# Gate rows of the adaptive modulation: broadcast sums through an all-ones matmul, with the bias preloaded by DMA

A Trainium2 kernel in raw Bass, reviewed for correctness before it was run.

## The reference

~~~python
import math
import jax, jax.numpy as jnp
from jax import lax
import numpy as np
D_MODEL = 1024
BATCH = 1
SEQ = 512
DEPTH = 1
CHUNK = 64
EPS = 1e-6
MIX_WIDTH = D_MODEL
POOL_WIDTH = MIX_WIDTH // 2
POOL_WINDOWS = (2, 4, 8, 16)
N_POOL_GROUPS = len(POOL_WINDOWS)
POOL_GROUP = POOL_WIDTH // N_POOL_GROUPS
ATTN_WIDTH = MIX_WIDTH - POOL_WIDTH
HEAD_DIM = 64
N_HEADS = ATTN_WIDTH // HEAD_DIM
IDX_HEADS = 8
IDX_DIM = 64
TOPK_MAX = 256
Q_BLOCK = 128
PEER_HEADS = 8
PEER_KEYS = 128
PEER_EXPERTS = PEER_KEYS * PEER_KEYS
PEER_QDIM = 256
PEER_TOPK = 16
PEER_BLOCK = 128
NEG = -1e30
IN_SIZES = (POOL_WIDTH, ATTN_WIDTH, ATTN_WIDTH, ATTN_WIDTH, IDX_HEADS * IDX_DIM, IDX_DIM, IDX_HEADS)
IN_WIDTH = sum(IN_SIZES)
IN_SPLITS = tuple(int(s) for s in np.cumsum(IN_SIZES)[:-1])
kernel_name = "hymba_pool_dsa_peer_block"
def rms_norm(x, g):
    xf = x.astype(jnp.float32)
    y = xf * lax.rsqrt(jnp.mean(xf * xf, axis=-1, keepdims=True) + EPS)
    return (y * g.astype(jnp.float32)).astype(x.dtype)
def alibi_slopes(n_heads):
    h = jnp.arange(1, n_heads + 1, dtype=jnp.float32)
    return jnp.exp2(-8.0 * h / n_heads)
def pool_mixer(u, pool_w, pool_scale, pool_out_g):
    B, S, _ = u.shape
    uf = u.astype(jnp.float32)
    cs = jnp.cumsum(uf, axis=1)
    t = jnp.arange(S)
    parts = []
    for gi, win in enumerate(POOL_WINDOWS):
        lo, hi = gi * POOL_GROUP, (gi + 1) * POOL_GROUP
        cg = cs[..., lo:hi]
        prev = jnp.pad(cg, ((0, 0), (win, 0), (0, 0)))[:, :S]
        cnt = jnp.minimum(t + 1, win).astype(jnp.float32)[None, :, None]
        parts.append((cg - prev) / cnt - uf[..., lo:hi])
    pooled = jnp.stack(parts, axis=2).astype(u.dtype)
    mixed = jnp.einsum('bsgc,gcd->bsgd', pooled, pool_w).reshape(B, S, POOL_WIDTH)
    return rms_norm(mixed * pool_scale, pool_out_g)
def sparse_attention(q, k, v, qi, ki, wi, slopes):
    B, S = q.shape[0], q.shape[1]
    topk = min(TOPK_MAX, S // 4)
    s_chunk = jnp.arange(S) // CHUNK
    scale = HEAD_DIM ** -0.5
    def block(j):
        start = j * Q_BLOCK
        qb = lax.dynamic_slice_in_dim(q, start, Q_BLOCK, axis=1)
        qib = lax.dynamic_slice_in_dim(qi, start, Q_BLOCK, axis=1)
        wib = lax.dynamic_slice_in_dim(wi, start, Q_BLOCK, axis=1)
        t = start + jnp.arange(Q_BLOCK)
        t_chunk = t // CHUNK
        dots = jnp.einsum('bqhd,bsd->bqhs', qib, ki).astype(jnp.float32) * (IDX_DIM ** -0.5)
        score = jnp.einsum('bqh,bqhs->bqs', wib.astype(jnp.float32), jax.nn.relu(dots))
        admissible = s_chunk[None, :] <= t_chunk[:, None]
        score = jnp.where(admissible[None], score, NEG)
        _, sel = lax.top_k(score, topk)
        valid = (sel // CHUNK) <= t_chunk[None, :, None]
        kg = jax.vmap(lambda kb, ib: kb[ib])(k, sel)
        vg = jax.vmap(lambda vb, ib: vb[ib])(v, sel)
        logits = jnp.einsum('bqhd,bqkhd->bqhk', qb, kg).astype(jnp.float32) * scale
        dist = jnp.abs(t[None, :, None] - sel).astype(jnp.float32)
        logits = logits - slopes[None, None, :, None] * dist[:, :, None, :]
        logits = jnp.where(valid[:, :, None, :], logits, NEG)
        p = jax.nn.softmax(logits, axis=-1).astype(v.dtype)
        return jnp.einsum('bqhk,bqkhd->bqhd', p, vg)
    outs = lax.map(block, jnp.arange(S // Q_BLOCK))
    return jnp.swapaxes(outs, 0, 1).reshape(B, S, N_HEADS, HEAD_DIM)
def peer_ffn(h, wq, sub_keys, u_tab, v_tab):
    B, S, D = h.shape
    hb = h.reshape((B * S) // PEER_BLOCK, PEER_BLOCK, D)
    half = PEER_QDIM // 2
    def block(xb):
        q = (xb @ wq).reshape(PEER_BLOCK, PEER_HEADS, 2, half)
        s = jnp.einsum('thpd,hpnd->thpn', q, sub_keys).astype(jnp.float32)
        s1, i1 = lax.top_k(s[:, :, 0], PEER_TOPK)
        s2, i2 = lax.top_k(s[:, :, 1], PEER_TOPK)
        cand = (s1[..., :, None] + s2[..., None, :]).reshape(PEER_BLOCK, PEER_HEADS, PEER_TOPK * PEER_TOPK)
        cand_id = (i1[..., :, None] * PEER_KEYS + i2[..., None, :]).reshape(PEER_BLOCK, PEER_HEADS, PEER_TOPK * PEER_TOPK)
        top_s, pos = lax.top_k(cand, PEER_TOPK)
        eid = jnp.take_along_axis(cand_id, pos, axis=-1)
        g = jax.nn.softmax(top_s, axis=-1)
        ug = u_tab[eid]
        a = jax.nn.gelu(jnp.einsum('td,thkd->thk', xb, ug).astype(jnp.float32), approximate=False)
        vg = v_tab[eid]
        return jnp.einsum('thk,thkd->td', (g * a).astype(xb.dtype), vg)
    return lax.map(block, hb).reshape(B, S, D)
def setup_inputs(seed: int = 0) -> dict:
    key = jax.random.key(seed)
    ks = jax.random.split(key, 18)
    f32 = jnp.float32
    L = DEPTH
    D = D_MODEL
    def nrm(k, shape, std):
        return std * jax.random.normal(k, shape, f32)
    def gain(k, shape):
        return 1.0 + 0.1 * jax.random.normal(k, shape, f32)
    return {
        "x": jax.random.normal(ks[0], (BATCH, SEQ, D), f32),
        "c": jax.random.normal(ks[1], (BATCH, D), f32),
        "ada_w": nrm(ks[2], (L, D, 6 * D), 0.5 * D ** -0.5),
        "ada_b": nrm(ks[3], (L, 6 * D), 0.02),
        "norm1_g": gain(ks[4], (L, D)),
        "w_in": nrm(ks[5], (L, D, IN_WIDTH), D ** -0.5),
        "pool_w": nrm(ks[6], (L, N_POOL_GROUPS, POOL_GROUP, POOL_GROUP), POOL_GROUP ** -0.5),
        "pool_scale": gain(ks[7], (L, POOL_WIDTH)),
        "pool_out_g": gain(ks[8], (L, POOL_WIDTH)),
        "q_norm_g": gain(ks[9], (L, HEAD_DIM)),
        "k_norm_g": gain(ks[10], (L, HEAD_DIM)),
        "attn_out_g": gain(ks[11], (L, N_HEADS, HEAD_DIM)),
        "w_out": nrm(ks[12], (L, MIX_WIDTH, D), MIX_WIDTH ** -0.5),
        "norm2_g": gain(ks[13], (L, D)),
        "peer_wq": nrm(ks[14], (L, D, PEER_HEADS * PEER_QDIM), D ** -0.5),
        "peer_subkeys": nrm(ks[15], (L, PEER_HEADS, 2, PEER_KEYS, PEER_QDIM // 2), (PEER_QDIM // 2) ** -0.5),
        "peer_u": nrm(ks[16], (L, PEER_EXPERTS, D), D ** -0.5),
        "peer_v": nrm(ks[17], (L, PEER_EXPERTS, D), PEER_HEADS ** -0.5),
    }
def reference(x, c, ada_w, ada_b, norm1_g, w_in, pool_w, pool_scale, pool_out_g,
              q_norm_g, k_norm_g, attn_out_g, w_out, norm2_g, peer_wq, peer_subkeys,
              peer_u, peer_v):
    B, S, D = x.shape
    slopes = alibi_slopes(N_HEADS)
    cond = jax.nn.silu(c)
    for l in range(DEPTH):
        mod = (cond @ ada_w[l] + ada_b[l])[:, None, :]
        sh1, sc1, g1, sh2, sc2, g2 = jnp.split(mod, 6, axis=-1)
        h = rms_norm(x, norm1_g[l]) * (1 + sc1) + sh1
        proj = h @ w_in[l]
        u, q, k, v, qi, ki, wi = jnp.split(proj, IN_SPLITS, axis=-1)
        pool_out = pool_mixer(u, pool_w[l], pool_scale[l], pool_out_g[l])
        q = rms_norm(q.reshape(B, S, N_HEADS, HEAD_DIM), q_norm_g[l])
        k = rms_norm(k.reshape(B, S, N_HEADS, HEAD_DIM), k_norm_g[l])
        v = v.reshape(B, S, N_HEADS, HEAD_DIM)
        qi = qi.reshape(B, S, IDX_HEADS, IDX_DIM)
        wi = wi * (IDX_HEADS ** -0.5)
        attn = sparse_attention(q, k, v, qi, ki, wi, slopes)
        attn_out = rms_norm(attn, attn_out_g[l]).reshape(B, S, ATTN_WIDTH)
        mixed = jnp.concatenate([pool_out, attn_out], axis=-1) @ w_out[l]
        x = x + g1 * mixed
        h2 = rms_norm(x, norm2_g[l]) * (1 + sc2) + sh2
        x = x + g2 * peer_ffn(h2, peer_wq[l], peer_subkeys[l], peer_u[l], peer_v[l])
    return x
_drawn_inputs = setup_inputs
def setup_inputs(seed=0):
    import zlib
    import numpy as np
    out = dict(_drawn_inputs(seed))
    spreads = {}
    factors = {'pool_out_g': 2.667, 'q_norm_g': 4.266, 'k_norm_g': 4.186, 'norm2_g': 2.742}
    for name, (base, spread) in spreads.items():
        noise = np.random.default_rng([zlib.crc32(name.encode()), seed]).standard_normal(out[name].shape)
        drawn = base * np.exp(spread * noise) if base else spread * noise
        out[name] = __import__('jax').numpy.asarray(drawn.astype(out[name].dtype))
    for name, factor in factors.items():
        out[name] = (out[name] * factor).astype(out[name].dtype)
    return out
~~~

## The kernel before

This version passed the check below.

Parts that the change does not touch are left out, as marked.

~~~python
from contextlib import ExitStack
import numpy as np
import concourse.bass as bass
from concourse import mybir
ALU = mybir.AluOpType
ACT = mybir.ActivationFunctionType
F32 = mybir.dt.float32
U32 = mybir.dt.uint32
AX_X = mybir.AxisListType.X
P = 128
D = 1024
KT = D // P
SEQ = 512
NT = SEQ // P
HEADS = 8
HD = 64
TOPK = 128
WIN = (2, 4, 8, 16)
EPS = 1e-6
MASKED = 1e30
TAKEN = -3e38
PH = 8
PK = 16
SLOTS = PH * PK
NB = 4
ITEM = [(ch, j) for ch in "uqk" for j in range(NT)] + [("ki", 0), ("wi", 0)] + [("v", j) for j in range(NT)]
ITEMS = len(ITEM)
AT_COLUMN = {"u": 0, "q": 512, "k": 1024, "v": 1536, "qi": 2048, "ki": 2560}
R_C, R_ADAB, R_N1, R_N2, R_OG, R_QG, R_KG, NROWS = 0, 8, 56, 64, 72, 80, 81, 82
C_ID, C_DIST, C_IOTA, C_HK, NCST = 0, 128, 640, 656, 672
IDX, TOP, ATT, END, PEER, PIECES = 0, 10, 27, 39, 50, 71
ATT_TURN, X2, XN2, H2_TURN, H2_MOD, H2_BACK = END + 2, END + 6, END + 7, END + 8, END + 9, END + 10
OUT_PROJ = (END, END + 1, END + 4, END + 5)
SPLIT = PEER + 9
QI_BEHIND = {X2: (0,), PEER + 7: (1, 2, 3)}
WEIGHT = [5] * TOP + [8] * (ATT - TOP) + [10] * (END - ATT) + [14] * (PEER - END) + [16] * (PIECES - PEER)
def constants():
# ... lines 38 to 45 left out
    for g, w in enumerate(WIN):
# ... lines 47 to 50 left out
        for n, m in enumerate((first, later, before)):
            at = NCST + (n * 4 + g) * P
            out[:, at:at + P] = m
    return out.astype(np.float32)
def hymba_block(nc, x, c, ada_w, ada_b, norm1_g, w_in, pool_w, pool_scale, pool_out_g, q_norm_g,
                k_norm_g, attn_out_g, w_out, norm2_g, peer_wq, peer_subkeys, peer_u, peer_v, const,
                out):
    spill = nc.dram_tensor("spill", (NT, 3, P, SEQ), F32).ap()
    x2_dram = nc.dram_tensor("x2_dram", (SEQ, D), F32).ap()
    with ExitStack() as ctx:
        def sb(name, shape, dt=F32):
            return ctx.enter_context(nc.sbuf_tensor(name, shape, dt))
        def bank(name):
            return ctx.enter_context(nc.psum_tensor(name, [P, 512], F32))
        def sem(name):
            return ctx.enter_context(nc.semaphore(name))
# ... lines 67 to 74 left out
        tile_in = sb("tile_in", [P, 3, SEQ])
        front = sb("front", [P, 4, D])
        attT = sb("attT", [P, 512])
        gate2 = sb("gate2", [P, D])
        fin = sb("fin", [P, D])
        cst = sb("cst", [P, NCST])
        bias = sb("bias", [P, 512])
        score = sb("score", [P, 512])
        lg = sb("lg", [P, 2, 512])
        pr = sb("pr", [P, 2, 512])
        prT = sb("prT", [P, 2, 512])
        cols = sb("cols", [P, 96])
        modc = sb("modc", [P, 64])
        small = sb("small", [P, 128])
        topv = sb("topv", [P, 64])
        topi = sb("topi", [P, 64], U32)
        topf = sb("topf", [P, 64])
        wk = sb("wk", [P, 512])
        cval = sb("cval", [P, SLOTS])
        cpos = sb("cpos", [P, 32], U32)
        cpart = sb("cpart", [P, 2, 32], U32)
        csel = sb("csel", [P, 2, 32])
        eid = sb("eid", [P, 2, SLOTS], U32)
        gates = sb("gates", [P, 2, SLOTS])
        dots = sb("dots", [P, 2, PK])
# ... lines 100 to 102 left out
        A = [bank("A0"), bank("A1")]
        T = [bank("T0"), bank("T1")]
        B = [bank("B0"), bank("B1")]
        acc = [bank("acc0"), bank("acc1")]
        ident = cst[:, C_ID:C_ID + P]
        xt = front[:, 0, :]
        h2T = front[:, 3, :]
# ... lines 110 to 120 left out
        prm = room[:, 14336:14464]
        partial = room[:, 14464:15488].rearrange("p (b n) -> p b n", b=2)
        modcol = acc[1][:, 128:176]
        chunks = [ring[:, 0:4, :], front[:, :, :]]
        chunks = [a.rearrange("p a n -> p (a n)") for a in chunks] + [room[:, 4096:8192]]
        chunks = [a.rearrange("p (k n) -> p k n", k=KT) for a in chunks]
        chunks.append(fin[:, :].rearrange("p (k n) -> p k n", k=KT))
        chunks.append(room[:, 8192:12288].rearrange("p (k n) -> p k n", k=KT))
        square = pr
        normed = prT
        pooled_sb = lg[:, 0, :]
        pool_n = lg[:, 1, :]
        gate1 = [wk[:, :], attT[:, :]]
        ones = sb("ones", [P, 1])
        scol = modc[:, 0:8]
        a1, b1, a2, b2 = (modc[:, 8 + 8 * n:16 + 8 * n] for n in range(4))
        g1c, g2c, ecol = modc[:, 40:48], modc[:, 48:56], modc[:, 56:64]
        ss8, var8, y8, t8 = (small[:, 8 * n:8 * n + 8] for n in range(4))
        m8, mn8, rs8, rr8 = (small[:, 32 + 8 * n:40 + 8 * n] for n in range(4))
        ssx, gsum, grec = small[:, 64:68], small[:, 72:80], small[:, 80:88]
        sspool = small[:, 68:72]
        rows_in = sem("rows_in")
        cst_in = sem("cst_in")
        x_in = [sem(f"x_in{j}") for j in range(NT)]
        chunk_in = [sem(f"chunk_in{b}") for b in range(5)]
        pool_in = sem("pool_in")
        sk_in = sem("sk_in")
        wout_in = sem("wout_in")
        wq_in = [sem(f"wq_in{g}") for g in range(4)]
# ... lines 150 to 162 left out
        scol_ready = sem("scol_ready")
        mod_taken = sem("mod_taken")
        xss_ready = sem("xss_ready")
        xn_ready = sem("xn_ready")
# ... lines 167 to 172 left out
        partial_ready = [sem(f"partial_ready{b}") for b in range(2)]
        modcol_ready = sem("modcol_ready")
        poolw_ready = sem("poolw_ready")
        pooled = sem("pooled")
        pooled_taken = sem("pooled_taken")
        mixed = sem("mixed")
        mixed_squared = sem("mixed_squared")
        mixed_taken = sem("mixed_taken")
        qi_done = sem("qi_done")
        qi_taken = sem("qi_taken")
        gains_in = sem("gains_in")
        wout_gated = sem("wout_gated")
        gate1_there = sem("gate1_there")
        row_ready = sem("row_ready")
        row_taken = sem("row_taken")
        gate2_taken = sem("gate2_taken")
        dotted = sem("dotted")
        relu_done = sem("relu_done")
        relu_used = sem("relu_used")
        logits = sem("logits")
        biased = sem("biased")
        expd = sem("expd")
        probT = sem("probT")
        probT_taken = sem("probT_taken")
        pv_done = sem("pv_done")
        att_read = sem("att_read")
        att_ready = sem("att_ready")
        attT_ready = sem("attT_ready")
# ... lines 201 to 222 left out
        dve_step = sem("dve_step")
        act_step = sem("act_step")
        pool_step = sem("pool_step")
        stream = [("ada", 0, 2), ("ada", 1, 0), ("ada", 2, 1), ("ada", 3, 2), ("in", "u", 0), ("in", "q", 1),
                  ("ada", 4, 2), ("in", "ki", 3), ("ada", 5, 2), ("in", "k", 0), ("ada", 6, 2), ("ada", 7, 2),
                  ("in", "v", 1), ("ada", 8, 2), ("ada", 9, 0), ("ada", 10, 2), ("ada", 11, 2), ("in", "qi", 4)]
        in_buffer = {b: [(kind, m) for kind, m, o in stream if o == b] for b in range(5)}
        at_stream = {(kind, m): (b, in_buffer[b].index((kind, m)) + 1) for kind, m, b in stream}
        BY_POOL = (6, 7, 8)
        DVE_ADA_AT = {0: 4, 1: 5, 12: 9, 13: 10, 14: 11}
        ADA_AT = {2: 4, 3: 5, 8: 6, 10: 7, 12: 8, 13: 9, 15: 10, 16: 11}
        GAINS_AT = 6
        GATE1_AT = 4
        MODS_AT = 16
        ROWS_AT = (5, 6, 17, 18)
        TURN_X = 2 * NT
        def item(i):
            return ITEM[i]
        def items_until(ch):
            return max(i for i in range(ITEMS) if item(i)[0] == ("wi" if ch == "ki" else ch)) + 1
        def chunk_loaded(eng, kind, m):
            b, count = at_stream[kind, m]
            eng.wait_ge(chunk_in[b], 16 * count)
            return chunks[b]
        def partial_made(eng, a):
            eng.wait_ge(partial_ready[a % 2], a // 2 + 1)
        def is_turned(i):
# ... lines 250 to 281 left out
        SLAB = {"q": 0, "pool": 2}
        TURNS = TURN_X + len(turn_plan)
# ... lines 284 to 298 left out
        def _(sp):
            rows = [(R_C, c.rearrange("a (r n) -> (a r) n", n=P), 8),
                    (R_ADAB, ada_b.rearrange("a (r n) -> (a r) n", n=P), 48),
                    (R_N1, norm1_g.rearrange("a (r n) -> (a r) n", n=P), 8),
                    (R_N2, norm2_g.rearrange("a (r n) -> (a r) n", n=P), 8),
                    (R_OG, pool_out_g.rearrange("a (r n) -> (a r) n", n=P), 4),
                    (R_OG + 4, attn_out_g.rearrange("a (r b) n -> (a r) (b n)", b=2), 4)]
            for at, src, n in rows:
                sp.dma_start(prm[at:at + n, :], src).then_inc(rows_in, 16)
            for half in range(2):
                for at, g in ((R_QG, q_norm_g), (R_KG, k_norm_g)):
                    sp.dma_start(prm[at:at + 1, half * HD:half * HD + HD], g).then_inc(rows_in, 16)
            sp.dma_start(cst[:, :], const[:, 0:NCST]).then_inc(cst_in, 16)
            for j in range(NT):
                sp.dma_start(x_all[:, j, :], x[0, j * P:(j + 1) * P, :]).then_inc(x_in[j], 16)
            def load_chunk(n):
# ... lines 315 to 319 left out
                if m == "qi":
                    sp.wait_ge(mixed, NT)
                at = m * 512 if kind == "ada" else AT_COLUMN[m]
                table = (ada_w if kind == "ada" else w_in)[0].rearrange("(k p) n -> p k n", p=P)
                w = HD + 8 if m == "ki" else 512
                sp.dma_start(chunks[b][:, :, 0:w], table[:, :, at:at + w]).then_inc(chunk_in[b], 16)
            for n in range(3):
                load_chunk(n)
            load_chunk(3)
            sp.dma_start(bands, const[:, NCST:].rearrange("p (b n) -> p b n", b=12)).then_inc(pool_in, 16)
            sp.dma_start(poolw, pool_w[0].rearrange("g c d -> c g d")).then_inc(pool_in, 16)
            sp.dma_start(pscale, pool_scale[0:1, :].broadcast_to([P, 512])).then_inc(pool_in, 16)
            for n in range(4, 8):
                load_chunk(n)
            sp.dma_start(wout_sb[:, :, :], w_out[0].rearrange("(k p) n -> p k n", p=P)).then_inc(wout_in, 16)
            sp.wait_ge(turned, TURN_X)
            sp.dma_start(sk_raw, peer_subkeys[0].rearrange("h s n d -> n (h s) d")).then_inc(sk_in, 16)
            for n in range(8, len(stream)):
                load_chunk(n)
            def load_queries(j):
                if j == 0:
                    for b in range(3):
                        sp.wait_ge(spilled[b], 16 * len(stage_plan[b::3]))
                    for n in (0, 2):
                        sp.dma_start(tile_in[:, n, :], spill[0, n]).then_inc(tile_loaded, 16)
# ... lines 345 to 358 left out
            load_queries(0)
            item_left(sp, ITEM.index(("wi", 0)))
            sp.dma_start(kidxT[HD:P, :], kidxT[0:HD, :]).then_inc(kidx_twice, 16)
            sp.wait_ge(modcol_ready, 12)
            load_wq(3)
            sp.wait_ge(turned, TURNS)
# ... lines 365 to 398 left out
        def _(pool):
            steps = 0
            pool.wait_ge(scol_ready, 1)
            for a in BY_POOL:
                w = chunk_loaded(pool, "ada", a)
                if a >= 2:
                    pool.wait_ge(modcol_ready, a - 1)
                nc.gpsimd.tensor_tensor(w, w, scol.unsqueeze(2).broadcast_to([P, KT, 512]), ALU.mult).then_inc(pool_step, 1)
                for half in (4, 2, 1):
                    steps += 1
                    pool.wait_ge(pool_step, steps)
                    o = w[:, 0:half, :] if half > 1 else partial[:, a % 2:a % 2 + 1, :]
                    nc.gpsimd.tensor_tensor(o, w[:, 0:half, :], w[:, half:2 * half, :], ALU.add).then_inc(
                        pool_step if half > 1 else partial_ready[a % 2], 1)
            for half in range(2):
                pool.wait_ge(row_taken, half + 1)
                pool.wait_ge(gains_in, KT)
                w = wout_sb[:, :, half * 512:(half + 1) * 512]
                nc.gpsimd.tensor_tensor(w, w, gate1[half].unsqueeze(1).broadcast_to([P, KT, 512]),
                                        ALU.mult).then_inc(wout_gated, 1)
            def gather(table, buf, landed, used, s):
# ... lines 420 to 432 left out
                        pool.wait_ge(experts_ready, s // (2 * PK) + 1)
                    gather(peer_u[0], ubuf, u_landed, u_used, s)
                if s == PK:
                    pool.wait_ge(qi_done, 4)
                if s >= PK:
                    gather(peer_v[0], vbuf, v_landed, v_used, s - PK)
        @block.tensor
        def _(pe):
            mm = nc.tensor.matmul
            pe.wait_ge(rows_in, 16 * 10)
            pe.wait_ge(cst_in, 16)
            nc.tensor.transpose(acc[1][:, 0:NROWS], prm[0:NROWS, :], ident[0:NROWS, 0:NROWS]).then_inc(rowsT_ready, 1)
            def ada_cols(a):
                partial_made(pe, a)
                for b in range(4):
                    last = mm(modcol[:, 4 * a + b:4 * a + b + 1], partial[:, a % 2, b * P:(b + 1) * P], ones[:, :],
                              start=True, stop=True)
                last.then_inc(modcol_ready, 1)
            pe.wait_ge(cols_ready, 1)
            for a in range(4):
                ada_cols(a)
            def turn_bank(n, src, blocks=4):
                if n >= 2:
                    pe.wait_ge(turn_taken, n - 1)
                for b in range(blocks):
                    last = nc.tensor.transpose(T[n % 2][:, b * P:(b + 1) * P], src[:, b * P:(b + 1) * P], ident)
                last.then_inc(turned, 1)
            def turn_x(j):
                pe.wait_ge(xn_ready, j + 1)
                for half in range(2):
                    turn_bank(2 * j + half, x_all[:, j, half * 512:(half + 1) * 512])
            turn_x(0)
            turn_x(1)
            turns = TURN_X
            for i in range(ITEMS + 2):
                if i < ITEMS:
# ... lines 469 to 475 left out
                    if ch == "wi":
                        item_left(pe, i - 1)
                        for t in range(NT):
                            last = nc.tensor.transpose(A[i % 2][:, 8 * t:8 * t + 8], kidxT[HD:HD + 8, t * P:(t + 1) * P],
                                                       ident[HD:HD + 8, HD:HD + 8])
                    else:
                        for k in range(KT):
                            if ch == "ki":
                                o, mine, every = A[i % 2][0:HD + 8, :], w[:, k, 0:HD + 8], hT[:, k, :]
                            else:
                                o, mine, every = A[i % 2][:, :], hT[:, k, j * P:(j + 1) * P], w[:, k, :]
                            last = mm(o, mine, every, start=(k == 0), stop=(k == KT - 1))
                    last.then_inc(projected, 1)
                if i + 2 < NT:
                    turn_x(i + 2)
                if i - 1 in ADA_AT:
                    ada_cols(ADA_AT[i - 1])
                if is_turned(i - 1):
                    pe.wait_ge(normed_ready[(i - 1) % 2], normed_count(i - 1))
                    turn_bank(turns, normed[:, (i - 1) % 2, :])
                    turns += 1
                if (j := pooled_at(i)) is not None:
                    pe.wait_ge(pool_in, 48)
                    pe.wait_ge(item_taken[j % 2], j // 2 + 1)
                    if j >= 1:
                        pe.wait_ge(pooled_taken, j)
                    for g in range(4):
                        o = B[0][:, g * P:(g + 1) * P]
                        last = mm(o, u_all[:, j, g * P:(g + 1) * P], bands[:, g if j == 0 else 4 + g, :],
                                  start=True, stop=(j == 0))
                        if j >= 1:
                            last = mm(o, u_all[:, j - 1, g * P:(g + 1) * P], bands[:, 8 + g, :], start=False, stop=True)
                    last.then_inc(pooled, 1)
                if (j := mix_at(i)) is not None:
# ... lines 510 to 513 left out
                    for g in range(4):
                        last = mm(B[1][:, g * P:(g + 1) * P], pooled_sb[:, g * P:(g + 1) * P],
                                  poolw[:, g * P:(g + 1) * P], start=True, stop=True)
                    last.then_inc(mixed, 1)
                if (j := poolturn_at(i)) is not None:
                    pe.wait_ge(mixed_taken, j + 1)
                    turn_bank(turns, pool_n)
                    turns += 1
                if keys_at(i) is not None:
                    g = keys_at(i)
                    pe.wait_ge(sk_in, 16)
                    turn_bank(turns, sk_raw[:, 4 * g:4 * g + 4, :].rearrange("p b n -> p (b n)"))
                    turns += 1
                if i in ROWS_AT:
                    r = ROWS_AT.index(i)
                    pe.wait_ge(gate1_there if r < 2 else mod_taken, 1)
                    if r >= 1:
                        pe.wait_ge(row_taken, min(r, 2))
                    col = (g1c, g2c)[r // 2]
                    for b in range(4):
                        k = 4 * (r % 2) + b
                        last = mm(acc[r // 3][:, b * P:(b + 1) * P], col[:, k:k + 1].broadcast_to([P, P]), ident,
                                  start=True, stop=True)
                    last.then_inc(row_ready, 1)
            def front_piece(j, i):
                W = keys_of(j)
                qT, qiT, plT = (tile_in[:, n, :] for n in range(3))
                if i < TOP:
                    if j == 0 or i >= 8:
                        return
                    if i == 0:
                        pe.wait_ge(tile_loaded, 16 * (j + 2))
                        pe.wait_ge(pscores_taken, 4 * j)
                    if i >= 2:
                        pe.wait_ge(relu_done, 8 * (j - 1) + i - 1)
                    o = HD * (i % 2)
                    pe.wait_ge(kidx_twice, 16)
                    mm(A[i % 2][:, 0:W], qiT[o:o + HD, (i // 2) * P:(i // 2 + 1) * P], kidxT[o:o + HD, 0:W],
                       start=True, stop=True).then_inc(dotted, 1)
                elif ATT <= i < END:
                    h = i - ATT
                    if h < HEADS:
# ... lines 556 to 564 left out
                        o = HD * (h % 2)
                        mm(A[h % 2][:, 0:W], qT[o:o + HD, (h // 2) * P:(h // 2 + 1) * P], keysT[o:o + HD, h // 2, 0:W],
                           start=True, stop=True).then_inc(logits, 1)
                    if 2 <= h < HEADS + 2:
                        h -= 2
# ... lines 570 to 616 left out
                elif i == H2_BACK:
                    for half in range(2):
                        pe.wait_ge(h2T_ready, 2 * j + half + 1)
                        for b in range(4):
                            k = 4 * half + b
                            last = nc.tensor.transpose(T[half][:, b * P:(b + 1) * P], h2T[:, k * P:(k + 1) * P], ident)
                        last.then_inc(h2_turned, 1)
                elif i >= PEER:
                    g, b = divmod(i - PEER, 4)
                    if b == 0 and 1 <= g <= 4:
# ... lines 627 to 632 left out
                        for m in range(4):
                            last = mm(A[(g - 1) % 2][:, m * P:(m + 1) * P], prT[:, 0, m * P:(m + 1) * P],
                                      skT[:, 4 * (g - 1) + m, :], start=True, stop=True)
                        last.then_inc(pscores, 1)
                    if g < 4:
                        if b == 0:
                            pe.wait_ge(wq_in[g], 16)
                            pe.wait_ge(h2T_ready, 2 * j + 2)
                            if 4 * j + g >= 1:
                                pe.wait_ge(pq_taken, 4 * j + g)
                        for k in range(KT):
                            last = mm(B[1][:, b * P:(b + 1) * P], wq_sb[:, g, k, b * P:(b + 1) * P],
                                      h2T[:, k * P:(k + 1) * P], start=(k == 0), stop=(k == KT - 1))
                        if b == 3:
                            last.then_inc(pq_done, 1)
            def qi_block(b):
                w = chunk_loaded(pe, "in", "qi")
                if b == 0:
                    pe.wait_ge(gate2_taken, 2)
                    pe.wait_ge(mod_taken, 1)
                if b >= 2:
                    pe.wait_ge(qi_taken, b - 1)
                for k in range(KT):
                    last = mm(acc[b % 2][:, 0:SEQ - P], w[:, k, b * P:(b + 1) * P], hT[:, k, P:SEQ],
                              start=(k == 0), stop=(k == KT - 1))
                last.then_inc(qi_done, 1)
            for i in range(SPLIT):
                front_piece(0, i)
                for b in QI_BEHIND.get(i, ()):
                    qi_block(b)
            for s in range(NT * SLOTS + PK):
                m = s - PK
                if m >= 0:
# ... lines 666 to 672 left out
                    for half in range(2):
                        last = mm(acc[half][:, :], diag[:, m % NB, :], vbuf[m % NB][:, half * 512:(half + 1) * 512],
                                  start=(r == 0), stop=(r == SLOTS - 1))
                    last.then_inc(v_used, 1)
# ... lines 677 to 679 left out
        def _(act):
# ... lines 681 to 686 left out
            act.wait_ge(cols_ready, 1)
            fn(ecol, cols[:, R_C:R_C + 8], ACT.Exp, scale=-1.0).then_inc(exp_c, 1)
            for j in range(NT):
                act.wait_ge(x_in[j], 16)
# ... lines 691 to 702 left out
            for i in range(ITEMS):
# ... lines 704 to 706 left out
                if ch == "u":
                    fn(u_all[:, j, :], src, ACT.Copy).then_inc(item_taken[i % 2], 1)
                elif ch in ("q", "k"):
                    if normed_count(i) > 1:
                        act.wait_ge(normed_ready[i % 2], normed_count(i) - 1)
                    fn(square[:, i % 2, :], src, ACT.Square).then_inc(item_squared, 1)
                elif ch == "v":
                    fn(vals[:, j, :], src, ACT.Copy).then_inc(item_taken[i % 2], 1)
                elif ch == "ki":
                    fn(kidxT[0:HD + 8, :], A[i % 2][0:HD + 8, :], ACT.Copy).then_inc(item_taken[i % 2], 1)
                else:
                    fn(widx[:, :, :].rearrange("p j h -> p (j h)"), src[:, 0:8 * NT], ACT.Copy,
                       scale=float(np.float32(8 ** -0.5)) * HD ** -0.5).then_inc(item_taken[i % 2], 1)
                if (t := pooled_at(i)) is not None:
                    act.wait_ge(pooled, t + 1)
                    if t >= 1:
                        act.wait_ge(mixed_taken, t)
                    fn(pooled_sb, B[0][:, :], ACT.Copy).then_inc(pooled_taken, 1)
                if (t := mix_at(i)) is not None:
                    act.wait_ge(mixed, t + 1)
                    fn(pooled_sb, B[1][:, :], ACT.Square, accum_out=sspool[:, t:t + 1]).then_inc(mixed_squared, 1)
                save_staged(i - 1)
                if i in ROWS_AT[:2]:
                    half = ROWS_AT.index(i)
                    act.wait_ge(row_ready, half + 1)
                    fn(gate1[half], acc[0][:, :], ACT.Copy).then_inc(row_taken, 1)
                if GAINS_AT <= i < GAINS_AT + 8:
                    k = i - GAINS_AT
                    act.wait_ge(wout_in, 16)
                    fn(wout_sb[:, k, :], wout_sb[:, k, :], ACT.Copy,
                       scale=cols[:, R_OG + k:R_OG + k + 1]).then_inc(gains_in, 1)
            def front_piece(j, i):
                W = keys_of(j)
                if i < TOP:
                    i -= 1
                    if j == 0 or not 0 <= i < 8:
                        return
                    n = 8 * (j - 1) + i
# ... lines 745 to 747 left out
                    else:
                        act.wait_ge(probT, 8 * j)
                        if n >= 2:
                            act.wait_ge(relu_used, n - 1)
                    fn(pr[:, i % 2, 0:W], A[i % 2][:, 0:W], ACT.Relu).then_inc(relu_done, 1)
                elif ATT <= i < END:
                    h = i - ATT - 1
                    if 0 <= h < HEADS:
# ... lines 756 to 759 left out
                        if h < 2 and j >= 1:
                            act.wait_ge(relu_used, 8 * j)
                        fn(pr[:, h % 2, 0:W], lg[:, h % 2, 0:W], ACT.Exp, bias=mn8[:, h:h + 1], scale=-1.0,
                           accum_out=rs8[:, h:h + 1]).then_inc(expd, 1)
                    h -= 2
                    if 0 <= h < HEADS:
# ... lines 766 to 769 left out
                        if n >= 2:
                            act.wait_ge(pv_done, n - 1)
                        fn(prT[:, h % 2, 0:W], T[h % 2][:, 0:W], ACT.Copy).then_inc(probT_taken, 1)
                elif i == ATT_TURN + 1:
                    if j == 0:
                        act.wait_ge(wout_gated, 2)
                    act.wait_ge(attT_ready, j + 1)
                    if j >= 1:
                        act.wait_ge(out_proj, j)
                    fn(attT[:, :], T[0][:, :], ACT.Copy).then_inc(attT_taken, 1)
                elif i == X2:
                    act.wait_ge(x2_ready, j + 1)
                    if j >= 1:
                        act.wait_ge(pq_done, 4 * j)
                    fn(h2T, xt, ACT.Square, accum_out=ssx[:, 0:1]).then_inc(x2_squared, 1)
                elif i == H2_BACK + 1:
                    for half in range(2):
                        act.wait_ge(h2_turned, 2 * j + half + 1)
                        fn(front[:, 1 + j % 2, half * 512:(half + 1) * 512], T[half][:, :], ACT.Copy).then_inc(h2_ready, 1)
                elif i >= PEER:
                    g, b = divmod(i - PEER, 4)
                    if b == 3 and g >= 1:
                        act.wait_ge(gate_in, 4 * j + g)
                        g2 = gates[:, j % 2, 32 * (g - 1):32 * g]
                        fn(g2, g2, ACT.Exp).then_inc(gate_exp, 1)
                    if b == 3 and g < 4:
                        act.wait_ge(pq_done, 4 * j + g + 1)
                        if g == 0:
                            act.wait_ge(pv_done, 8 * j + 8)
                        else:
                            act.wait_ge(pscores, 4 * j + g)
                        fn(prT[:, 0, :], B[1][:, :], ACT.Copy).then_inc(pq_taken, 1)
            def qi_block(b):
                act.wait_ge(qi_done, b + 1)
                if b >= 2:
                    act.wait_ge(qi_saved[b % 2], 16)
                o = fin[:, 512 * (b % 2):512 * (b % 2) + SEQ - P]
                fn(o, acc[b % 2][:, 0:SEQ - P], ACT.Copy).then_inc(qi_taken, 1)
                act.wait_ge(qi_taken, b + 1)
                act.dma_start(spill[1:NT, 1, :, b * P:(b + 1) * P].rearrange("j p n -> p j n"),
# ... lines 810 to 814 left out
            for s in range(NT * SLOTS + PK):
                m = s - PK
                n, k = divmod(s, PK)
                if k == 0 and n >= 1:
                    act.wait_ge(u_used, PK * n)
                    if n >= 3:
                        act.wait_ge(wts_ready, n - 2)
                    fn(gel[:, (n - 1) % 2, :], dots[:, (n - 1) % 2, :], ACT.Gelu).then_inc(gelu_done, 1)
                if m >= 0:
                    q = m // PK
                    act.wait_ge(wts_ready, q + 1)
                    if m >= NB:
                        act.wait_ge(v_used, m - NB + 1)
                    fn(diag[:, m % NB, :], ident, ACT.Copy, scale=wts[:, q % 2, k:k + 1]).then_inc(diag_ready, 1)
                for piece in behind.get(s, ()):
                    front_piece(*piece)
        @block.vector
        def _(dve):
            steps, newest = [0], []
            v = nc.vector
            def step(ins):
                steps[0] += 1
                return tell(ins, dve_step, steps[0])
            def tell(ins, s, value):
                ins.then_inc(s, 1)
                newest[:] = [(s, value)]
# ... lines 841 to 864 left out
            def ada_partial(a):
                w, marks = chunk_loaded(dve, "ada", a), [newest[0], newest[0]]
                if a >= 2:
                    dve.wait_ge(modcol_ready, a - 1)
                for k in range(KT):
                    for half in range(2):
# ... lines 871 to 884 left out
            for a in range(4):
                ada_partial(a)
            dve.wait_ge(modcol_ready, 4)
            step(v.tensor_tensor(b1, modcol[:, 0:8], cols[:, R_ADAB:R_ADAB + 8], ALU.add))
            step(v.tensor_tensor(a1, modcol[:, 8:16], cols[:, R_ADAB + 8:R_ADAB + 16], ALU.add))
# ... lines 890 to 904 left out
            def take_turn(what, j):
# ... lines 906 to 914 left out
                else:
# ... lines 916 to 919 left out
                    if what == "q":
                        last = v.tensor_scalar(stage[:, e % 3, :], src[:, :], cols[:, R_QG:R_QG + 1], None, ALU.mult)
                    else:
                        last = v.tensor_copy(stage[:, e % 3, :], src[:, :])
                tell(last, turn_taken, turns)
            for i in range(ITEMS + 2):
                if i < ITEMS:
# ... lines 927 to 929 left out
                    if ch in ("q", "k"):
                        dve.wait_ge(item_squared, sum(1 for m in range(i + 1) if item(m)[0] in ("q", "k")))
                        step(after().reduce_sum(ss8, square[:, b, :].rearrange("p (h n) -> p h n", h=8), AX_X))
                        step(after().tensor_scalar(var8, ss8, 1.0 / HD, EPS, ALU.mult, ALU.add))
                        rsqrt(y8, var8, t8)
                        step(after().tensor_tensor(y8, y8, cst[:, C_HK:C_HK + 8] if ch == "q" else cst[:, C_HK + 8:C_HK + 16], ALU.mult))
                        dve.wait_ge(turned, turns)
                        tell(after().tensor_tensor(n3, A[b][:, :].rearrange("p (h n) -> p h n", h=8),
                                                   y8.unsqueeze(2).broadcast_to([P, 8, HD]), ALU.mult),
                             normed_ready[b], normed_count(i))
                if is_turned(i - 1):
                    take_turn(*item(i - 1))
                if (j := mix_at(i)) is not None:
                    dve.wait_ge(mixed_squared, j + 1)
                    step(after().tensor_scalar(var8[:, 0:1], sspool[:, j:j + 1], 1.0 / 512, EPS, ALU.mult, ALU.add))
                    rsqrt(y8[:, 0:1], var8[:, 0:1], t8[:, 0:1])
                    dve.wait_ge(turned, turns)
                    tell(after().tensor_scalar(pool_n, B[1][:, :], y8[:, 0:1], None, ALU.mult), mixed_taken, j + 1)
                if (j := poolturn_at(i)) is not None:
                    take_turn("pool", j)
                if keys_at(i) is not None:
                    take_turn("keys", keys_at(i))
                if i in DVE_ADA_AT:
                    ada_partial(DVE_ADA_AT[i])
                if i == GATE1_AT:
                    dve.wait_ge(modcol_ready, 6)
                    tell(v.tensor_tensor(g1c, modcol[:, 16:24], cols[:, R_ADAB + 16:R_ADAB + 24], ALU.add), gate1_there, 1)
                if i == MODS_AT:
                    dve.wait_ge(modcol_ready, 12)
                    ab = cols[:, R_ADAB:R_ADAB + 48]
                    v.tensor_tensor(g2c, modcol[:, 40:48], ab[:, 40:48], ALU.add)
                    v.tensor_tensor(b2, modcol[:, 24:32], ab[:, 24:32], ALU.add)
                    step(v.tensor_tensor(a2, modcol[:, 32:40], ab[:, 32:40], ALU.add))
                    tell(after().scalar_tensor_tensor(out=a2, in0=a2, scalar=1.0, in1=cols[:, R_N2:R_N2 + 8],
                                                      op0=ALU.add, op1=ALU.mult), mod_taken, 1)
                if i in ROWS_AT[2:]:
                    r = ROWS_AT.index(i)
                    half = slice(512 * (r % 2), 512 * (r % 2) + 512)
                    dve.wait_ge(row_ready, r + 1)
                    tell(v.tensor_copy(gate2[:, half], acc[r // 3][:, :]), gate2_taken, r - 1)
            def front_piece(j, i):
                W = keys_of(j)
                dist = cst[:, C_DIST + SEQ - W:C_DIST + SEQ]
                if i < TOP:
                    i -= 2
                    if j == 0 or i < 0:
                        return
                    n = 8 * (j - 1) + i
                    if i == 0:
                        dve.wait_ge(attT_ready, j)
                    else:
                        dve.wait_ge(relu_used, n)
# ... lines 982 to 985 left out
                    else:
                        ins = v.scalar_tensor_tensor(out=score[:, 0:W], in0=pr[:, i % 2, 0:W], scalar=w,
                                                     in1=score[:, 0:W], op0=ALU.mult, op1=ALU.add)
                    tell(ins, relu_used, n + 1)
                elif i < ATT:
                    if j == 0:
# ... lines 992 to 1144 left out
_INS = ["x", "c", "ada_w", "ada_b", "norm1_g", "w_in", "pool_w", "pool_scale", "pool_out_g", "q_norm_g",
        "k_norm_g", "attn_out_g", "w_out", "norm2_g", "peer_wq", "peer_subkeys", "peer_u", "peer_v"]
def kernel(**inputs):
# ... lines 1148 to 1153 left out
    for name in _INS + ["const"]:
        a = constants() if name == "const" else _np.ascontiguousarray(inputs[name])
        arrays[f"in_{name}"] = a
        args.append(nc.dram_tensor(f"in_{name}", a.shape, _mybir.dt.from_np(a.dtype), kind="ExternalInput").ap())
    out = nc.dram_tensor("out_0", (1, SEQ, D), F32, kind="ExternalOutput").ap()
# ... lines 1159 to 1162 left out
~~~

## The change

The change makes the two residual gates directly as rows present on every partition. For the four gate chunks (4, 5, 10, 11) one matmul with a 128x128 all-ones stationary operand sums the partial products into `acc[0]`. VectorE then adds that bank to `gate1` and `gate2` rows that already hold the DMA-broadcast `ada_b`. This replaces the old path of column sums, bias add, identity-matmul broadcast and copy, drops several semaphores and columns, and lets the second norm's modulation be finished at trip 14.

~~~diff
--- before.py
+++ after.py
@@ -83,9 +83,9 @@
         lg = sb("lg", [P, 2, 512])
         pr = sb("pr", [P, 2, 512])
         prT = sb("prT", [P, 2, 512])
         cols = sb("cols", [P, 96])
-        modc = sb("modc", [P, 64])
+        modc = sb("modc", [P, 48])
         small = sb("small", [P, 128])
         topv = sb("topv", [P, 64])
         topi = sb("topi", [P, 64], U32)
         topf = sb("topf", [P, 64])
@@ -130,12 +130,12 @@
         normed = prT
         pooled_sb = lg[:, 0, :]
         pool_n = lg[:, 1, :]
         gate1 = [wk[:, :], attT[:, :]]
-        ones = sb("ones", [P, 1])
+        ones = sb("ones", [P, P])
         scol = modc[:, 0:8]
         a1, b1, a2, b2 = (modc[:, 8 + 8 * n:16 + 8 * n] for n in range(4))
-        g1c, g2c, ecol = modc[:, 40:48], modc[:, 48:56], modc[:, 56:64]
+        ecol = modc[:, 40:48]
         ss8, var8, y8, t8 = (small[:, 8 * n:8 * n + 8] for n in range(4))
         m8, mn8, rs8, rr8 = (small[:, 32 + 8 * n:40 + 8 * n] for n in range(4))
         ssx, gsum, grec = small[:, 64:68], small[:, 72:80], small[:, 80:88]
         sspool = small[:, 68:72]
@@ -181,12 +181,10 @@
         qi_done = sem("qi_done")
         qi_taken = sem("qi_taken")
         gains_in = sem("gains_in")
         wout_gated = sem("wout_gated")
-        gate1_there = sem("gate1_there")
-        row_ready = sem("row_ready")
+        gate_bias_in = sem("gate_bias_in")
         row_taken = sem("row_taken")
-        gate2_taken = sem("gate2_taken")
         dotted = sem("dotted")
         relu_done = sem("relu_done")
         relu_used = sem("relu_used")
         logits = sem("logits")
@@ -231,11 +229,11 @@
         BY_POOL = (6, 7, 8)
         DVE_ADA_AT = {0: 4, 1: 5, 12: 9, 13: 10, 14: 11}
         ADA_AT = {2: 4, 3: 5, 8: 6, 10: 7, 12: 8, 13: 9, 15: 10, 16: 11}
         GAINS_AT = 6
-        GATE1_AT = 4
-        MODS_AT = 16
-        ROWS_AT = (5, 6, 17, 18)
+        GATES = (4, 5, 10, 11)
+        ROW_AT = {4: 0, 5: 1, 17: 2, 18: 3}
+        MODS_AT = 14
         TURN_X = 2 * NT
         def item(i):
             return ITEM[i]
         def items_until(ch):
@@ -328,8 +326,11 @@
             load_chunk(3)
             sp.dma_start(bands, const[:, NCST:].rearrange("p (b n) -> p b n", b=12)).then_inc(pool_in, 16)
             sp.dma_start(poolw, pool_w[0].rearrange("g c d -> c g d")).then_inc(pool_in, 16)
             sp.dma_start(pscale, pool_scale[0:1, :].broadcast_to([P, 512])).then_inc(pool_in, 16)
+            for half in range(2):
+                for row, at in ((gate1[half], 2 * D), (gate2[:, half * 512:(half + 1) * 512], 5 * D)):
+                    sp.dma_start(row, ada_b[0:1, at + 512 * half:at + 512 * half + 512].broadcast_to([P, 512])).then_inc(gate_bias_in, 16)
             for n in range(4, 8):
                 load_chunk(n)
             sp.dma_start(wout_sb[:, :, :], w_out[0].rearrange("(k p) n -> p k n", p=P)).then_inc(wout_in, 16)
             sp.wait_ge(turned, TURN_X)
@@ -441,17 +442,22 @@
             mm = nc.tensor.matmul
             pe.wait_ge(rows_in, 16 * 10)
             pe.wait_ge(cst_in, 16)
             nc.tensor.transpose(acc[1][:, 0:NROWS], prm[0:NROWS, :], ident[0:NROWS, 0:NROWS]).then_inc(rowsT_ready, 1)
-            def ada_cols(a):
+            def ada_sum(a):
                 partial_made(pe, a)
-                for b in range(4):
-                    last = mm(modcol[:, 4 * a + b:4 * a + b + 1], partial[:, a % 2, b * P:(b + 1) * P], ones[:, :],
-                              start=True, stop=True)
+                if a in GATES:
+                    if GATES.index(a) >= 1:
+                        pe.wait_ge(row_taken, GATES.index(a))
+                    last = mm(acc[0][:, :], ones[:, :], partial[:, a % 2, :], start=True, stop=True)
+                else:
+                    for b in range(4):
+                        last = mm(modcol[:, 4 * a + b:4 * a + b + 1], partial[:, a % 2, b * P:(b + 1) * P], ones[:, 0:1],
+                                  start=True, stop=True)
                 last.then_inc(modcol_ready, 1)
             pe.wait_ge(cols_ready, 1)
             for a in range(4):
-                ada_cols(a)
+                ada_sum(a)
             def turn_bank(n, src, blocks=4):
                 if n >= 2:
                     pe.wait_ge(turn_taken, n - 1)
                 for b in range(blocks):
@@ -488,9 +494,9 @@
                     last.then_inc(projected, 1)
                 if i + 2 < NT:
                     turn_x(i + 2)
                 if i - 1 in ADA_AT:
-                    ada_cols(ADA_AT[i - 1])
+                    ada_sum(ADA_AT[i - 1])
                 if is_turned(i - 1):
                     pe.wait_ge(normed_ready[(i - 1) % 2], normed_count(i - 1))
                     turn_bank(turns, normed[:, (i - 1) % 2, :])
                     turns += 1
@@ -523,19 +529,8 @@
                     g = keys_at(i)
                     pe.wait_ge(sk_in, 16)
                     turn_bank(turns, sk_raw[:, 4 * g:4 * g + 4, :].rearrange("p b n -> p (b n)"))
                     turns += 1
-                if i in ROWS_AT:
-                    r = ROWS_AT.index(i)
-                    pe.wait_ge(gate1_there if r < 2 else mod_taken, 1)
-                    if r >= 1:
-                        pe.wait_ge(row_taken, min(r, 2))
-                    col = (g1c, g2c)[r // 2]
-                    for b in range(4):
-                        k = 4 * (r % 2) + b
-                        last = mm(acc[r // 3][:, b * P:(b + 1) * P], col[:, k:k + 1].broadcast_to([P, P]), ident,
-                                  start=True, stop=True)
-                    last.then_inc(row_ready, 1)
             def front_piece(j, i):
                 W = keys_of(j)
                 qT, qiT, plT = (tile_in[:, n, :] for n in range(3))
                 if i < TOP:
@@ -647,9 +642,9 @@
                             last.then_inc(pq_done, 1)
             def qi_block(b):
                 w = chunk_loaded(pe, "in", "qi")
                 if b == 0:
-                    pe.wait_ge(gate2_taken, 2)
+                    pe.wait_ge(row_taken, 4)
                     pe.wait_ge(mod_taken, 1)
                 if b >= 2:
                     pe.wait_ge(qi_taken, b - 1)
                 for k in range(KT):
@@ -725,12 +720,8 @@
                 if (t := mix_at(i)) is not None:
                     act.wait_ge(mixed, t + 1)
                     fn(pooled_sb, B[1][:, :], ACT.Square, accum_out=sspool[:, t:t + 1]).then_inc(mixed_squared, 1)
                 save_staged(i - 1)
-                if i in ROWS_AT[:2]:
-                    half = ROWS_AT.index(i)
-                    act.wait_ge(row_ready, half + 1)
-                    fn(gate1[half], acc[0][:, :], ACT.Copy).then_inc(row_taken, 1)
                 if GAINS_AT <= i < GAINS_AT + 8:
                     k = i - GAINS_AT
                     act.wait_ge(wout_in, 16)
                     fn(wout_sb[:, k, :], wout_sb[:, k, :], ACT.Copy,
@@ -950,24 +941,21 @@
                 if keys_at(i) is not None:
                     take_turn("keys", keys_at(i))
                 if i in DVE_ADA_AT:
                     ada_partial(DVE_ADA_AT[i])
-                if i == GATE1_AT:
-                    dve.wait_ge(modcol_ready, 6)
-                    tell(v.tensor_tensor(g1c, modcol[:, 16:24], cols[:, R_ADAB + 16:R_ADAB + 24], ALU.add), gate1_there, 1)
                 if i == MODS_AT:
-                    dve.wait_ge(modcol_ready, 12)
+                    dve.wait_ge(modcol_ready, 10)
                     ab = cols[:, R_ADAB:R_ADAB + 48]
-                    v.tensor_tensor(g2c, modcol[:, 40:48], ab[:, 40:48], ALU.add)
                     v.tensor_tensor(b2, modcol[:, 24:32], ab[:, 24:32], ALU.add)
                     step(v.tensor_tensor(a2, modcol[:, 32:40], ab[:, 32:40], ALU.add))
                     tell(after().scalar_tensor_tensor(out=a2, in0=a2, scalar=1.0, in1=cols[:, R_N2:R_N2 + 8],
                                                       op0=ALU.add, op1=ALU.mult), mod_taken, 1)
-                if i in ROWS_AT[2:]:
-                    r = ROWS_AT.index(i)
-                    half = slice(512 * (r % 2), 512 * (r % 2) + 512)
-                    dve.wait_ge(row_ready, r + 1)
-                    tell(v.tensor_copy(gate2[:, half], acc[r // 3][:, :]), gate2_taken, r - 1)
+                if i in ROW_AT:
+                    r = ROW_AT[i]
+                    row = (gate1[0], gate1[1], gate2[:, 0:512], gate2[:, 512:1024])[r]
+                    dve.wait_ge(modcol_ready, GATES[r] + 1)
+                    dve.wait_ge(gate_bias_in, 64)
+                    tell(v.tensor_tensor(row, row, acc[0][:, :], ALU.add), row_taken, r + 1)
             def front_piece(j, i):
                 W = keys_of(j)
                 dist = cst[:, C_DIST + SEQ - W:C_DIST + SEQ]
                 if i < TOP:
~~~

## The check

The check is the build for the chip, then a run in the instruction-level simulator with its race detector on. The run must end, and the outputs must be finite and agree with the reference within bounds. The ways it can end:

A. it passes
B. a data race: two accesses to the same memory (SBUF, PSUM or DRAM) that nothing orders, a PSUM bank conflict among them
C. a semaphore race: a wait that different increments can meet, or an increment or clear that is not ordered with a wait and can change what the wait sees
D. deadlock or hang: instructions wait on each other for ever, whether the build finds the cycle, the simulator stops, or the run times out
E. NaN or inf turns up in an output or on the way
F. wrong values: finite, but they differ from the reference by more than the check allows
G. a read of memory that was never written or still holds another tile's data, or an access out of bounds
H. the build refuses the kernel: no space, an operand or instruction that the hardware rules do not allow, or a check of the builder such as low-precision accumulation
I. the chip stops the program with an error

## The review, before the run

**PE against VectorE on `acc[0]` (least trusted).** All four gate chunks share one bank, so `ada_sum` waits `row_taken >= GATES.index(a)`, and VectorE raises `row_taken` in `ROW_AT = {4: 0, 5: 1, 17: 2, 18: 3}`. PE runs chunk `ADA_AT[i - 1]` in trip i: chunk 4 in trip 3, 5 in trip 4, 10 in trip 16, 11 in trip 17.
- Chunk 4: no wait is needed, since `acc[0]` has no visible earlier user.
- Chunk 5: PE trip 4 waits `row_taken >= 1`, which VectorE raises at the end of its own trip 4.
- Chunk 10: PE trip 16 waits for 2, raised in VectorE trip 5. Safe.
- Chunk 11: PE trip 17 waits for 3, raised at the end of VectorE trip 17.

Two of these waits point into the same trip, from near its start on PE to its end on VectorE. On PE, `ada_sum` precedes the trip's item turn, pooled, mix, pool turn and key turn. On VectorE, `if i in ROW_AT` follows `mix_at`, `poolturn_at` and `keys_at`, and each of those waits for PE or ACT work of that trip. If any is active at 4 or 17, a cycle closes. VectorE waits for `turned` or `mixed_squared`, PE cannot issue that work before `ada_sum` returns, and `ada_sum` waits for the row add behind it.

The old code had no such inversion. PE made its rows at the end of the trip, and `ada_cols` waited only for the partial.

The schedule functions are not shown, but there are hints:
- ACT copies `pooled_sb` for tile t only after `mixed_taken >= t`. Mix t-1 must therefore sit in an earlier ACT trip than pooled t. With separate pooled and mix slots, that suggests one pool step every two trips. A chain starting at trip 1, 2 or 3 puts a mix or a pool turn in trip 4.
- The loop runs to `ITEMS + 2`, and SP waits `modcol_ready, 12` (PE trip 17) before `turned, TURNS`. Both fit key turns that run through trip 17.

The q work in trip 4 is not a problem by itself. PE projects item 4 before `ada_sum(5)`, and item 3 is a `u`, which appears to need no turn. Putting rows 0 and 2 at VectorE trips 3 and 16 would have removed the dependence.

**Preloaded rows.** SP writes `wk`, `attT` and both halves of `gate2` after `load_chunk(3)`, with no wait for earlier users. The old code first wrote `gate1` at ACT trip 5 and `gate2` at VectorE trip 17. An omitted early scratch use, such as the x square output in `gate2`, would race. None is visible. The four DMAs give 64, and VectorE waits for 64.

**Checked and found safe.**
- `modcol_ready` still rises once per chunk in order, so the waits 5, 6, 11 and 12 and the `partial` reuse wait `a - 1` hold.
- `MODS_AT = 14` waits for 10, which `ada_partial(11)` already needs in that trip. Chunks 6 to 9 fill columns 24:40, all that is read. Later gate sums go to `acc[0]`, so PE leaves the `acc[1]` bank alone until `qi_block`, which waits `mod_taken`.
- `qi_block(0)` waits `row_taken >= 4`, so the last read of `acc[0]` is done.
- Pool's `row_taken >= half + 1` still covers `gate1[half]`. Only VectorE now raises that semaphore.
- `ones.T @ partial` gives the column sum on every partition. The output is 512 fp32, exactly one PSUM bank, with `start=True`.
- Bias offsets `2 * D` and `5 * D` match gates 1 and 2.
- `modc` at 48 columns holds `scol`, four vectors and `ecol`.
- `ones` grows by 508 bytes per partition and `modc` shrinks by 64. The omitted memset must cover all of `ones`.
- Summation order differs only by fp32 rounding.

Chances: A 37%, B 9%, C 1%, D 45%, E 1%, F 2%, G 2%, H 3%, I 0%.

Forecast: D

## The result

The version deadlocked.

~~~text
DeadlockException: Deadlock detected!
simulate(): machine quiescent with 14 timeline(s) still parked — deadlock:
  core 0 I-11596: parked on SemWait { wait: SyncWait { sync_type: semaphore, id: 144, ant_name: Some("turned"), wait_mode: sem_ge_imm, wait_value: Some(9), wait_reg: None }, receive_overhead_ns: 7 }
  core 0 I-11598: parked on DeviceAcquire { device: Engine { engine: DVE, component: WAIT_STAGE }, role: OTHER, parts: DeviceParts { mask: 65535, mode: 0 } }
  core 0 I-189: parked on SemWait { wait: SyncWait { sync_type: semaphore, id: 154, ant_name: Some("modcol_ready"), wait_mode: sem_ge_imm, wait_value: Some(6), wait_reg: None }, receive_overhead_ns: 35 }
  core 0 I-191: parked on DeviceAcquire { device: Engine { engine: Pool, component: WAIT_STAGE }, role: OTHER, parts: DeviceParts { mask: 65535, mode: 0 } }
  core 0 I-193: parked on DeviceAcquire { device: Engine { engine: Pool, component: WAIT_STAGE }, role: OTHER, parts: DeviceParts { mask: 65535, mode: 0 } }
  core 0 I-195: parked on DeviceAcquire { device: Engine { engine: Pool, component: WAIT_STAGE }, role: OTHER, parts: DeviceParts { mask: 65535, mode: 0 } }
  core 0 I-197: parked on DeviceAcquire { device: Engine { engine: Pool, component: WAIT_STAGE }, role: OTHER, parts: DeviceParts { mask: 65535, mode: 0 } }
  core 0 I-5470: parked on DeviceAcquire { device: Engine { engine: PE, component: WAIT_STAGE }, role: OTHER, parts: DeviceParts { mask: 65535, mode: 0 } }
  core 0 I-5470: parked on SemWait { wait: SyncWait { sync_type: semaphore, id: 166, ant_name: Some("row_taken"), wait_mode: sem_ge_imm, wait_value: Some(1), wait_reg: None }, receive_overhead_ns: 29 }
  core 0 I-5473: parked on DeviceAcquire { device: Engine { engine: PE, component: WAIT_STAGE }, role: OTHER, parts: DeviceParts { mask: 65535, mode: 0 } }
  core 0 I-9125: parked on SemWait { wait: SyncWait { sync_type: semaphore, id: 156, ant_name: Some("pooled"), wait_mode: sem_ge_imm, wait_value: Some(2), wait_reg: None }, receive_overhead_ns: 4 }
  core 0 I-98: parked on SemWait { wait: SyncWait { sync_type: semaphore, id: 146, ant_name: Some("projected"), wait_mode: sem_ge_imm, wait_value: Some(8), wait_reg: None }, receive_overhead_ns: 0 }
  Core 0: PE waits for DVE, DVE waits for PE.
  Core 0: PE is stuck at I-5470 (Matmult, kernel.py:451): row_taken (Sem166) is 0 and must be >= 1. DVE I-11599 (TensorTensor, kernel.py:957) would add 1, but comes 2 instructions after I-11596, where DVE is stuck; 3 more instructions would add to it.
[cut]
~~~

## The repair

A later version passed the same check. Against the failing version:

~~~diff
--- before.py
+++ after.py
@@ -225,19 +225,19 @@
                   ("ada", 4, 2), ("in", "ki", 3), ("ada", 5, 2), ("in", "k", 0), ("ada", 6, 2), ("ada", 7, 2),
                   ("in", "v", 1), ("ada", 8, 2), ("ada", 9, 0), ("ada", 10, 2), ("ada", 11, 2), ("in", "qi", 4)]
         in_buffer = {b: [(kind, m) for kind, m, o in stream if o == b] for b in range(5)}
         at_stream = {(kind, m): (b, in_buffer[b].index((kind, m)) + 1) for kind, m, b in stream}
         BY_POOL = (6, 7, 8)
         DVE_ADA_AT = {0: 4, 1: 5, 12: 9, 13: 10, 14: 11}
         ADA_AT = {2: 4, 3: 5, 8: 6, 10: 7, 12: 8, 13: 9, 15: 10, 16: 11}
         GAINS_AT = 6
         GATES = (4, 5, 10, 11)
-        ROW_AT = {4: 0, 5: 1, 17: 2, 18: 3}
+        ROW_AT = {3: 0, 5: 1, 16: 2, 18: 3}
         MODS_AT = 14
         TURN_X = 2 * NT
         def item(i):
             return ITEM[i]
         def items_until(ch):
             return max(i for i in range(ITEMS) if item(i)[0] == ("wi" if ch == "ki" else ch)) + 1
         def chunk_loaded(eng, kind, m):
             b, count = at_stream[kind, m]
             eng.wait_ge(chunk_in[b], 16 * count)
~~~

## Why

**The cycle.** One bank, `acc[0]`, serves all four gate chunks. PE may therefore not sum the next gate chunk until VectorE has added the previous one into its row: `pe.wait_ge(row_taken, GATES.index(a))`.

In the printed code a PE wait for `row_taken` at 1 occurs only in `ada_sum(5)`, because `GATES.index(5)` is 1. PE calls it through `if i - 1 in ADA_AT`. `ADA_AT` maps 3 to 5, so this is PE trip 4. The increment comes from the row add for `r = 0`, which `ROW_AT = {4: 0, 5: 1, 17: 2, 18: 3}` puts in VectorE trip 4.

In code order on PE, trip 4 runs the projection of item 4, then `ada_sum(5)`, and only then the item turn, the pooled, mix and pool-turn steps, and the key turn. On VectorE, trip 4 runs the item work, the item turn, mix, pool turn and key turn, and only then `if i in ROW_AT`. The wait sits early in PE's trip and its release sits at the end of VectorE's trip.

**The message.** VectorE is stuck at I-11596, waiting for `turned` at 9. The x turns account for `TURN_X = 2 * NT` = 8, so this is the first turn after them. PE has not issued it, since it stands behind I-5470, the matmul in `ada_sum(5)`. That matmul waits for `row_taken` at 1. The row add I-11599 would raise it, but it comes two instructions after I-11596. So PE waits for VectorE and VectorE waits for PE.

Item 4 is a `q`, whose norm chain takes many VectorE instructions. A wait two instructions before the row add therefore lies at the end of that chain or after it, in the tail of trip 4.

Other parked engines follow from this:
- Pool waits for `modcol_ready` at 6, its `a - 1` for chunk 7. Chunks 0 to 4 give 5, and chunk 5 is the blocked sum.
- ACT waits for `pooled` at 2, a PE step that also follows `ada_sum(5)`.

**The repair.** It changes one line, to `ROW_AT = {3: 0, 5: 1, 16: 2, 18: 3}`. Row 0 now lies in VectorE trip 3 and needs `modcol_ready` at 5. PE reaches that in its trip 3 with chunk 4, which has no `row_taken` wait. The `row_taken` wait of `ada_sum(5)` in PE trip 4 is then met by VectorE trip 3, and the row add there needs PE's chunk 4 of trip 3. This wait no longer points into its own trip.

Moving 17 to 16 does the same for chunk 11. PE sums chunk 10 in trip 16 after `row_taken` at 2 from VectorE trip 5. VectorE adds row 2 in trip 16, and PE trip 17 finds `row_taken` at 3. Entries 5 and 18 are unchanged.

This removes the cycle rather than hiding it: every wait and the shared bank remain. The run of the repaired version passed.

**Not settled.** `poolturn_at` and `keys_at` are not printed, so whether the ninth turn is a pool turn or a key turn is open. Item 3 is a `u`, which makes an item turn unlikely. ACT points to the pool chain: it can finish item 4 but not item 5, and PE trip 3 is complete, so the second pooled step belongs to trip 4.

The run stopped at the first cycle. It does not show whether the old entry 17 would have deadlocked too. No run with only entry 4 moved to 3 is shown.

## On a chip

The same hang would be expected on a chip, ending in an execution timeout, though it was not run there. The code closes a cycle of semaphore waits between two in-order instruction streams. The Trainium skill's page "Debugging Trainium Hangs" lists an unsatisfiable set of semaphore waits as a cause of kernel hangs.

## The review in hindsight

The forecast was D, and the review named the actual wait. The deciding step was to place both ends inside one trip: "Two of these waits point into the same trip, from near its start on PE to its end on VectorE." It then listed what VectorE must pass before the row add, including `turned`, which is where the run stuck.

It also named the repair: "Putting rows 0 and 2 at VectorE trips 3 and 16 would have removed the dependence."

Whether a turn is active in trip 4 was inferred from ACT's `mixed_taken` wait, because the schedule functions are left out. That fits the 37% left on A. The run confirms a turn there, the ninth. The suspicion about trip 17 rests on similar hints and remains untested, since the run stopped earlier. The worry over early users of the preloaded rows did not show up: the repair leaves those DMAs as they were, and that version passed.

## What to carry to other kernels

When a change makes one engine wait for another's release within an unrolled loop, write down the trip and the position inside the trip of both the wait and the release. If the wait stands early in the waiter's trip and the release late in the holder's same trip, look at every wait the holder meets before it. Any of them that needs later work of the waiter's trip closes a cycle. Moving the releasing instruction, its read and its increment together, back one trip can break it. Check then that its inputs are ready by that point, that nothing still uses the memory it writes, and that the waits before its new place close no other cycle.
